# A change to a kernel

A Trainium2 kernel in raw Bass. Each change is traced through the code before it is run; then its result is given, and at the end why.

## The inputs

From the reference program:

~~~python
D_MODEL = 2048
BATCH = 1
SEQ = 256
DEPTH = 1
MIX_WIDTH = D_MODEL
ATTN_WIDTH = MIX_WIDTH // 2
REC_WIDTH = MIX_WIDTH - ATTN_WIDTH
N_ATTN_HEADS = 8
V_HEAD_DIM = ATTN_WIDTH // N_ATTN_HEADS
QK_NOPE_DIM = 128
QK_ROPE_DIM = 64
QK_HEAD_DIM = QK_NOPE_DIM + QK_ROPE_DIM
Q_LORA_RANK = 512
KV_LORA_RANK = 256
ROPE_THETA = 10000.0
Q_BLOCK = 128
N_REC_HEADS = 8
REC_HEAD_DIM = REC_WIDTH // N_REC_HEADS
CONV_WIDTH = 4
LRU_C = 8.0
N_PEER_HEADS = 8
PEER_TOPK = 16
N_KEYS = 128
N_EXPERTS = N_KEYS * N_KEYS
PEER_QUERY_DIM = 256
PEER_HALF = PEER_QUERY_DIM // 2
TOKEN_CHUNK = 128
EPS = 1e-6
OFF_CQ = 0
OFF_CKV = OFF_CQ + Q_LORA_RANK
OFF_KR = OFF_CKV + KV_LORA_RANK
OFF_XR = OFF_KR + QK_ROPE_DIM
OFF_YG = OFF_XR + REC_WIDTH
IN_COLS = OFF_YG + REC_WIDTH
DEPTH_2 = 2
GRID_W = 64
CTX_LEN = 256
D_MLSTM = D_MODEL // 2
N_MLSTM_HEADS = 4
MLSTM_HEAD_DIM = D_MLSTM // N_MLSTM_HEADS
MLSTM_CHUNK = 64
QK_CONV = 3
N_DIR = 2
D_POOL = D_MODEL - D_MLSTM
D_SGU = D_MODEL
def setup_inputs(seed=0):
    out = dict(first_inputs(seed))
    for name, value in second_inputs(seed + 1).items():
        if name != "x":
            out[name + "_2"] = value
    return out
def setup_inputs(seed=0):
    import zlib
    import numpy as np
    out = dict(_drawn_inputs(seed))
    spreads = {}
    factors = {'b_rgate': 4.877,
     'b_igate': 2.826,
     'ffn_norm_g': 7.313,
     'ctx_2': 8.0,
     'c_ctx_2': 6.251,
     'ada_b_2': 5.298,
     'conv_qk_2': 54.424,
     'b_igate_2': 64.0,
     'b_fgate_2': 3.56,
     'mh_norm_g_2': 8.0,
     'pool_scale_2': 8.0,
     'sgu_ln_g_2': 8.0,
     'sgu_ln_b_2': 45.24,
     'b_sp_2': 7.182}
    for name, (base, spread) in spreads.items():
        noise = np.random.default_rng([zlib.crc32(name.encode()), seed]).standard_normal(out[name].shape)
        drawn = base * np.exp(spread * noise) if base else spread * noise
        out[name] = __import__('jax').numpy.asarray(drawn.astype(out[name].dtype))
    for name, factor in factors.items():
        out[name] = (out[name] * factor).astype(out[name].dtype)
    return out
~~~

## The kernel

This version passes the check below. Parts that the changes do not touch are left out, as marked.

~~~python
from contextlib import ExitStack
import numpy as np
import concourse.bass as bass
from concourse import mybir
F32 = mybir.dt.float32
F32R = mybir.dt.float32r
I32 = mybir.dt.int32
U32 = mybir.dt.uint32
ALU = mybir.AluOpType
ACT = mybir.ActivationFunctionType
AX = mybir.AxisListType
P = 128
D = 2048
S = 256
TT = S // P
KD = D // P
EPS, LN_EPS = 1e-6, 1e-5
NH, DN, DR = 8, 128, 64
DQ = DN + DR
ATT = REC = 1024
QL, KVL = 512, 256
RG_C = 8.0
PH, PK, NKEY = 8, 16, 128
MH, MD = 4, 256
GRID_W = 64
POOL_WINDOWS = (2, 4, 8, 16)
PG = 256
SH = 8
ALPHA = 4.0 ** 0.25
NEG = -1.0e30
RING = 4
PIECES = 4
BANKS = 8
ROWS = 10
N_ADA = 3 * D // 512
ROW_LIST = [("u", 0, j) for j in range(P)]
ROW_LIST += [("u", 1, _j) for _j in range(P)]
ROW_LIST += [("v", _tt, _j) for _tt in range(TT) for _j in range(P)]
ROW_AT = {row: n for n, row in enumerate(ROW_LIST)}
FIRST_ROWS, FIRST_PLACES = 18, 6
def row_slot(n):
    return n % FIRST_PLACES if n < FIRST_ROWS else (n - FIRST_ROWS + FIRST_PLACES) % ROWS
ADA_ORDER = tuple(range(24))
ADA_START = (0,)
ADA_ATT = {2 * n - 1: n for n in range(1, 9)}
ADA_OUT = (9, 10)
ADA_PEER = (11, 12, 13, 14)
ADA_POST = (22, 23)
LAT = (("l_q", 0), ("l_q", 1), ("l_k", 0), ("l_k", 1), ("l_g", 0), ("l_v", 0), ("l_v", 1), ("l_u", 0), ("l_u", 1),
       ("l_o", 0), ("l_o", 1), ("l_zp", 0), ("l_zp", 1), ("l_z", 0), ("l_z", 1))
LAT_ADA = {("l_q", 0): 15, ("l_k", 0): 16, ("l_v", 0): 17, ("l_u", 0): 18, ("l_o", 0): 19, ("l_zp", 0): 20,
           ("l_z", 0): 21}
LAT_HEAD = {("l_u", 1): 0, ("l_o", 0): 1, ("l_o", 1): 2, ("l_zp", 0): 3}
LO_POOL = ("l_u", "l_o", "l_zp", "l_z")
COLS = {}
_at = 0
for _name, _n in (("mix_g", 16), ("q_g", 4), ("kv_g", 2), ("attn_g", 8), ("rec_g", 8), ("conv_w", 32),
                  ("conv_b", 8), ("b_rg", 8), ("b_ig", 8), ("lam", 8), ("conv_qk", 48), ("ada_b", 96),
                  ("b_sp", 8), ("cond", 32), ("b_i", 1), ("b_f", 1)):
    COLS[_name] = (_at, _n)
    _at += _n
NCOLS = _at
CONSTS = {}
_at = 0
for _name, _n in (("ident", 128), ("upto", 128), ("zeros", 128), ("from", 128), ("ones", 128), ("iota", 16),
                  ("freq", 32), ("sum4", 2)):
    CONSTS[_name] = (_at, _n)
    _at += _n
NCONSTS = _at
class Plan:
    def __init__(self):
        self.unit, self.slot, self.release, self.loads = {}, {}, [], []
        self.used = self.piece_used = 0
        self.lo = {"dve": 0, "pool": 0}
        self.piece, self.piece_release, self.piece_lo = {}, [], []
    def units(self, name, n):
        for i in range(n):
            self.unit[name, i] = len(self.unit)
    def gemm(self, name, chunks, slots, units, width):
        for c in range(chunks):
            for i in range(units):
                self.unit[name, c * units + i] = len(self.unit)
            for s in range(slots):
                self.slot[name, c, s] = len(self.loads)
                self.loads.append((name, c, s, width))
                if s < slots - 1:
                    self.used += 1
                    self.release.append(("used", self.used))
                else:
                    self.release.append(("unit", self.unit[name, (c + 1) * units - 1]))
# ... lines 91 to 107 left out
    def split_gemm(self, name, chunks, units):
        for c in range(chunks):
            self.split_chunk(name, c, units)
    def turn(self, c):
        self.unit["adaT", c] = len(self.unit)
    def ada(self, chunks):
        for n, c in enumerate(chunks):
            self.gemm(("ada", c), 1, 4, 1, 2048)
            if n:
                self.unit["adaT", chunks[n - 1]] = len(self.unit)
        if chunks:
            self.unit["adaT", chunks[-1]] = len(self.unit)
    def mlstm(self, h):
        for name in ("mb", "ms"):
            for i in (2 * h, 2 * h + 1):
                self.unit[name, i] = len(self.unit)
def make_plan():
    p = Plan()
    p.ada(ADA_START)
    p.units("xT", 8)
    p.gemm("in_q", 1, 4, 2, 2048)
# ... lines 129 to 136 left out
    p.units("qkT", 16)
    for step in range(2 * NH + 2):
        for name, lag in (("score", 0), ("probT", 1), ("pv", 2)):
            if 0 <= step - lag < 2 * NH:
                p.unit[name, step - lag] = len(p.unit)
        if step in ADA_ATT:
            p.ada((ADA_ATT[step],))
    p.units("rec_ss", 1)
    p.units("attT", 4)
    p.gemm("w_out", 4, 4, 2, 2048)
    p.ada(ADA_OUT)
    p.units("fT", 8)
    for c in range(4):
        p.gemm(("pq", c), 1, 4, 4, 2048)
        p.units(("psc", c), TT)
    p.ada(ADA_PEER)
    p.gemm("c_k", 2, 4, 4, 2048)
    p.gemm("c_g", 1, 1, 1, 256)
    p.gemm("c_v", 2, 4, 2, 2048)
    p.units("x2T", 8)
    for step in LAT:
        name, c = step
        if step in LAT_ADA:
            p.gemm(("ada", LAT_ADA[step]), 1, 4, 1, 2048)
        if name == "l_g":
            p.gemm("l_g", 1, 1, 1, 256)
        else:
            p.split_chunk(name, c, 4 if name in ("l_q", "l_k") else 2)
        if step in LAT_ADA:
            p.turn(LAT_ADA[step])
        if step == ("l_u", 0):
            p.units("gT", 1)
            p.mlstm(0)
        if step in LAT_HEAD:
            h = LAT_HEAD[step]
            for i in range(4):
                p.unit["mn", 4 * h + i] = len(p.unit)
            if h + 1 < MH:
                p.mlstm(h + 1)
        if step == ("l_zp", 1):
            p.units("rT", 4)
            p.units("yp", 4)
        if step == ("l_z", 0):
            for i in range(4):
                p.unit["yT", i] = len(p.unit)
# ... lines 182 to 184 left out
    p.split_gemm("w_even", 4, 2)
    p.ada(ADA_POST)
    p.units("x3T", 8)
    p.split_gemm("odd", 12, 2)
# ... lines 189 to 193 left out
def build(nc, t, out):
    plan = make_plan()
    ctx = ExitStack()
    with ctx:
        def sb(name, n, dt=F32):
            return ctx.enter_context(nc.sbuf_tensor(name, [P, n], dt))
        sems = {}
        def sem(name):
            if name not in sems:
                sems[name] = ctx.enter_context(nc.semaphore(name))
            return sems[name]
# ... lines 205 to 207 left out
        X = sb("X", TT * D)
        HT = sb("HT", KD * S)
        XN = sb("XN", TT * D)
        W = sb("W", 22336)
        base = ring_base + 4 * (RING + PIECES) * 2048
        assert nc.sbuf_base == base + 4 * (3 * 4096 + 22336)
        def over(name, words):
            return nc.alloc_sbuf_tensor_at(name, [P, KD * S], F32R, offset=base + 4 * words)\
                .ap().rearrange("p (k s) -> p k s", k=KD)
        HI = over("hi", 4096)
        LO_EVEN = over("lo_even", 12288)
        HI_Y = over("hi_y", 12288 + 16392)
        LO_Y = over("lo_y", 12288 + 10248)
        LO_ODD = over("lo_odd", 8192)
        GATE_W = nc.alloc_sbuf_tensor_at("gate_w", [P, 512], F32R, offset=base + 4 * (12288 + 10248)).ap()
        col = sb("col", NCOLS)
        cst = sb("cst", NCONSTS)
        ada = sb("ada", 2 * 48 * 2)
        stat = sb("stat", 288)
        pos = sb("pos", TT, I32)
        psum = ctx.enter_context(nc.psum_tensor("psum", [P, BANKS * 512], F32))
        def w(at, n):
            return W[:, at:at + n]
        heads_g = w(21144, 2 * DQ)
        trig = w(21568, 2 * TT * 32)
        def column(name, i=0):
            at = COLS[name][0] + i
            return col[:, at:at + 1]
        def column8(name):
            return col[:, COLS[name][0]:COLS[name][0] + 8]
        def const(name, lo=0, hi=None):
            at, n = CONSTS[name]
            return cst[:, at + lo:at + (n if hi is None else hi)]
        def st(at, n=1):
            return stat[:, at:at + n]
        IDENT = const("ident")
        ONES = const("ones")
        CAUSAL = cst[:, CONSTS["zeros"][0]:CONSTS["zeros"][0] + 256]
        FWD_MASK = cst[:, CONSTS["upto"][0]:CONSTS["upto"][0] + 256]
        BWD_MASK = CAUSAL
# ... lines 248 to 252 left out
        XR = w(0, 2072).rearrange("p (j s) -> p j s", j=8)
        GA = w(0, 2048)
        XC = w(2072, 2048)
        xc3 = XC.rearrange("p (j s) -> p j s", j=8)
        RR = w(4120, 2048)
        II = w(6168, 2048)
        YG = w(8216, 2048)
        WG = w(10264, 2048).rearrange("p (g h n) -> p g h n", g=2, h=8)
        TMP = w(10264, 2048)
        CQ = w(12312, 1024).rearrange("p (t n) -> p t n", t=TT)
        CKR = w(13336, 640).rearrange("p (t n) -> p t n", t=TT)
        CQT = w(13976, 1024).rearrange("p (k s) -> p k s", k=4)
        CKVT = w(15000, 512).rearrange("p (k s) -> p k s", k=2)
        QR = w(15512, 3072).rearrange("p (t n) -> p t n", t=TT)
        qr4 = w(15512, 3072).rearrange("p (t h n) -> p t h n", t=TT, h=NH)
        KV = X[:, :].rearrange("p (t n) -> p t n", t=TT)
        kv4 = X[:, :].rearrange("p (t h n) -> p t h n", t=TT, h=NH)
        kr4 = w(18584, 1024).rearrange("p (t h n) -> p t h n", t=TT, h=NH)
        SQ = w(19608, 1536)
        AO = w(12312, 2048).rearrange("p (t n) -> p t n", t=TT)
        SC = w(19608, 512).rearrange("p (b n) -> p b n", b=2)
        PR = w(20120, 512).rearrange("p (b n) -> p b n", b=2)
        PT = w(20632, 512).rearrange("p (b n) -> p b n", b=2)
        MIX = w(15512, 4096).rearrange("p (k s) -> p k s", k=KD)
        QT = HT[:, 0:2048].rearrange("p (h s) -> p h s", h=NH)
        KT = HT[:, 2048:4096].rearrange("p (h s) -> p h s", h=NH)
        QRT = XN[0:DR, 0:2048].rearrange("p (h s) -> p h s", h=NH)
        KRT = XN[0:DR, 2048:4096].rearrange("p (h s) -> p h s", h=NH)
        PQ = w(0, 4096).rearrange("p (k s) -> p k s", k=KD)
        KEYS = w(4096, 2048).rearrange("p (k n) -> p k n", k=KD)
        SS = w(6144, 4096).rearrange("p (t k n) -> p t k n", t=TT, k=16)
        GF = w(10240, 2048)
# ... lines 285 to 287 left out
        TOP = w(10432, 32).rearrange("p (h n) -> p h n", h=2)
        POS = w(10464, 32).bitcast(U32).rearrange("p (h n) -> p h n", h=2)
        HALF_I = w(10496, 64).bitcast(U32)
        HALF_F = w(10560, 64)
        PICK = w(10624, 64)
        CAND = w(10752, 512)
        cand4 = CAND.rearrange("p (h a b) -> p h a b", h=2, a=PK)
        cand3 = CAND.rearrange("p (h c) -> p h c", h=2)
        HOT = w(11264, 1024)
        EARLY_ROWS = nc.alloc_sbuf_tensor_at("early_rows", [P, PIECES * 2048], F32,
                                             offset=ring_base + 4 * RING * 2048).ap()
        ROW = [w(14336, 2048), w(12288, 2048)]
# ... lines 300 to 308 left out
        def row_place(n):
            slot = row_slot(n)
            return ROW[slot], sem(f"row_full{slot}"), 16 * slot_turn[n]
        def row_taken(eng, n):
            eng.wait_ge(sem("row_used"), n + 1)
        EIDX = w(21568, 256).bitcast(I32)
        PGATE = w(21824, 256)
        PACT = w(22080, 256)
        KC2 = w(16392, 2048).rearrange("p (j s) -> p j s", j=8)
        VC = w(18440, 2056).rearrange("p (t h n) -> p t h n", t=TT, h=MH)
        LIF = w(20496, 1024).rearrange("p (g s) -> p g s", g=2)
        QL2 = w(4096, 2048).rearrange("p (j s) -> p j s", j=8)
        KL2 = w(6144, 2048).rearrange("p (j s) -> p j s", j=8)
        VL = w(8192, 2056).rearrange("p (t h n) -> p t h n", t=TT, h=MH)
        DEC = [w(10248, 1024).rearrange("p (k s) -> p k s", k=4),
               w(11272, 1024).rearrange("p (k s) -> p k s", k=4)]
        GROWS = w(12296, 2048).rearrange("p (g s) -> p g s", g=4)
        ZP = w(12296, 2048).rearrange("p (t n) -> p t n", t=TT)
        OG = w(14344, 2048).rearrange("p (t n) -> p t n", t=TT)
        ZT = [w(14344 + 1024 * c, 1024).rearrange("p (t n) -> p t n", t=TT) for c in range(2)]
        UP = XN[:, 0:2048].rearrange("p (t n) -> p t n", t=TT)
        HM = XN[:, 2048:4096].rearrange("p (t n) -> p t n", t=TT)
        POOLW = w(4096, 2048).rearrange("p (k n) -> p k n", k=8)
        RT = w(6144, 2048).rearrange("p (k s) -> p k s", k=8)
        PSC = w(8192, 1024)
        MHG = w(9216, 1024)
        WHOLE_Y = w(4096, 2048).rearrange("p (b n) -> p b n", b=4)
        GBC = w(0, 2048)
        LNB = w(2048, 2048)
        LNG = w(6144, 2048)
        WHOLE = w(8192, 2048).rearrange("p (b n) -> p b n", b=4)
# ... lines 340 to 342 left out
        SLG = w(12288, 2048)
        SLB = w(14336, 2048)
        WSP = w(16384, 1024).rearrange("p (h n) -> p h n", h=SH)
        GBC1 = w(4096, 2048)
        LNG1 = w(17408, 2048)
        LNB1 = w(19456, 2048)
        ada_v = ada[:, :].rearrange("p (l k c) -> p l k c", l=2, k=48)
        POOLC = w(21568, 512)
        cond_s = sb("cond_s", 64)
        ADAROW = sb("adarow", 512)[:, :]
        def bank(key):
            b = plan.unit[key] % BANKS
            return psum[:, 512 * b:512 * b + 512]
        def wait_unit(eng, key):
            u = plan.unit[key]
            eng.wait_ge(sem(f"bank_full{u % BANKS}"), u // BANKS + 1)
        def give(ins, key):
            u = plan.unit[key]
            ins.then_inc(sem(f"bank_free{u % BANKS}"), 1)
        def gave(eng, key):
            u = plan.unit[key]
            eng.wait_ge(sem(f"bank_free{u % BANKS}"), u // BANKS + 1)
        def chain(eng, name):
            count = [0]
            def seq(ins):
                count[0] += 1
                ins.then_inc(sem(name), 1)
                eng.wait_ge(sem(name), count[0])
            return seq
# ... lines 372 to 396 left out
        def _(pool):
            nc.gpsimd.memset(cond_s[:, 32:64], 0.0).then_inc(sem("cond_zero"), 1)
            nc.gpsimd.memset(XR[:, :, 0:3], 0.0).then_inc(sem("padded"), 1)
            for n, (table, tt, j) in enumerate(ROW_LIST):
                if table == "u" and j % 32 == 0:
                    pool.wait_ge(sem(f"idx_ready{tt}"), j // 32 + 1)
                if slot_before[n] is not None:
                    row_taken(pool, slot_before[n])
                elif row_slot(n) == 6:
# ... lines 406 to 416 left out
            def whole_lo(name, hi, lo, whole, units):
                for i in units:
                    n = i // 2
                    pool.wait_ge(sem(name + "_act"), n + 1)
                    nc.gpsimd.tensor_tensor(lo[:, 2 * i:2 * i + 2, :],
                                            whole[:, n % 2, :].rearrange("p (a s) -> p a s", a=2),
                                            hi[:, 2 * i:2 * i + 2, :], ALU.subtract).then_inc(sem(name + "_pool"), 1)
            whole_lo("x2T", HI, LO_EVEN, WHOLE, range(0, 8, 2))
            for name, c in LAT:
                if name in LO_POOL:
                    for j in range(8):
# ... lines 428 to 438 left out
        def _(pe):
            def open_unit(key):
                u = plan.unit[key]
                if u >= BANKS:
                    pe.wait_ge(sem(f"bank_free{u % BANKS}"), u // BANKS)
                return bank(key)
            def close(ins, key):
                ins.then_inc(sem(f"bank_full{plan.unit[key] % BANKS}"), 1)
            def slot_of(name, c, s):
                n = plan.slot[name, c, s]
                pe.wait_ge(sem(f"slot_full{n % RING}"), 16 * (n // RING + 1))
                return ring[:, 2048 * (n % RING):2048 * (n % RING) + 2048]
# ... lines 451 to 465 left out
            def feature_gemm(name, chunks, rhs):
                for c in range(chunks):
                    o = [open_unit((name, 4 * c + m4)) for m4 in range(4)]
                    for s in range(4):
                        sl = slot_of(name, c, s)
                        for kk in range(4):
                            k = 4 * s + kk
                            for m4 in range(4):
                                m = nc.tensor.matmul(o[m4][:, 0:S], sl[:, kk * 512 + m4 * P:kk * 512 + m4 * P + P],
                                                     rhs[:, k, :], start=(k == 0), stop=(k == KD - 1))
                                if k == KD - 1:
                                    close(m, (name, 4 * c + m4))
                        if s < 3:
                            m.then_inc(sem("slot_used"), 1)
            def split_chunk(name, c, hi, lo, features, later=None):
                n_units = 4 if features else 2
                o = [open_unit((name, n_units * c + i)) for i in range(n_units)]
                for j in range(8):
                    n = plan.piece[name, c, j]
                    eng, count = plan.piece_lo[n]
                    pe.wait_ge(sem("lo_" + eng), count)
                    if j == 4 and later is not None:
                        wait_split(later, 4)
                    pc = split[:, 2048 * (n % PIECES):2048 * (n % PIECES) + 2048]
                    for kk in range(2):
                        k = 2 * j + kk
                        whi, wlo = pc[:, 512 * kk:512 * kk + 512], pc[:, 1024 + 512 * kk:1536 + 512 * kk]
                        for i in range(n_units):
# ... lines 494 to 500 left out
                            for b, (lhs, rhs) in enumerate(terms):
                                m = nc.tensor.matmul(dst, lhs, rhs, start=(k == 0 and b == 0),
                                                     stop=(k == KD - 1 and b == 2))
                            if k == KD - 1:
                                close(m, (name, n_units * c + i))
                    if j < 7:
                        m.then_inc(sem("piece_used"), 1)
            def split_gemm(name, chunks, lo):
                for c in range(chunks):
                    split_chunk(name, c, HI, lo, False)
            def ada_chunk(c):
                name = ("ada", c)
                if c == 0:
                    pe.wait_ge(sem("cond_ready"), 1)
# ... lines 515 to 523 left out
            def ada_turn(c):
                pe.wait_ge(sem("adarow_ready"), ADA_ORDER.index(c) + 1)
                o = open_unit(("adaT", c))
                for a in range(4):
                    m = nc.tensor.matmul(o[:, 2 * a:2 * a + 2], ADAROW[:, a * P:(a + 1) * P], const("sum4"),
                                         start=True, stop=True)
                close(m, ("adaT", c))
            def ada_group(chunks):
                for n, c in enumerate(chunks):
                    ada_chunk(c)
                    if n:
                        ada_turn(chunks[n - 1])
                if chunks:
                    ada_turn(chunks[-1])
            def gate_gemm(name, rhs):
                sl = slot_of(name, 0, 0)
                o = open_unit((name, 0))
                for g in range(2):
                    for k in range(KD):
                        m = nc.tensor.matmul(o[0:8, g * S:g * S + S], sl[:, k * 16 + 8 * g:k * 16 + 8 * g + 8],
                                             rhs[:, k, :], start=(k == 0), stop=(k == KD - 1))
                close(m, (name, 0))
            def split_gates(name, lo):
                pe.wait_ge(sem("gate_w_lo"), 1)
                o = open_unit((name, 0))
                for g in range(2):
                    for k in range(KD):
                        a = k * 16 + 8 * g
                        for b, (wt, x_) in enumerate(((GATE_W[:, a:a + 8], HI), (GATE_W[:, a:a + 8], lo),
                                                      (GATE_W[:, 256 + a:264 + a], HI))):
                            m = nc.tensor.matmul(o[0:8, g * S:g * S + S], wt, x_[:, k, :],
                                                 start=(k == 0 and b == 0), stop=(k == KD - 1 and b == 2))
                close(m, (name, 0))
            def transposes(name, tiles, src, first=0):
                for i in range(first, tiles // 2):
                    o = open_unit((name, i))
                    for kk in range(2):
                        for tt in range(TT):
                            m = nc.tensor.transpose(o[:, kk * S + tt * P:kk * S + (tt + 1) * P],
                                                    src(2 * i + kk, tt), IDENT)
                    close(m, (name, i))
            def wait_split(name, n=4):
                pe.wait_ge(sem(name + "_act"), n)
                pe.wait_ge(sem(name + "_pool"), n)
                pe.wait_ge(sem(name + "_dve"), n)
            def wait_T(name):
                pe.wait_ge(sem(name + "_act"), 4)
                pe.wait_ge(sem(name + "_dve"), 4)
            pe.wait_ge(sem("const_loaded"), 16)
            ada_group(ADA_START)
            pe.wait_ge(sem("xn_ready"), TT)
            transposes("xT", KD, lambda k, tt: xn3[:, tt, k * P:(k + 1) * P])
# ... lines 576 to 604 left out
            for step in range(2 * NH + 2):
# ... lines 606 to 629 left out
                if step in ADA_ATT:
                    ada_group((ADA_ATT[step],))
            pe.wait_ge(sem("rec_sq"), 1)
            o = open_unit(("rec_ss", 0))
# ... lines 634 to 640 left out
            token_gemm("w_out", 4, MIX)
            ada_group(ADA_OUT)
            pe.wait_ge(sem("fn_ready"), TT)
            transposes("fT", KD, lambda k, tt: xn3[:, tt, k * P:(k + 1) * P])
            wait_T("fT")
            pe.wait_ge(sem("keys_loaded"), 16)
            for c in range(4):
                feature_gemm(("pq", c), 1, ht)
                pe.wait_ge(sem("pq_ready"), 4 * c + 4)
                for tt in range(TT):
                    o = open_unit((("psc", c), tt))
                    for a in range(4):
                        k = 4 * c + a
                        m = nc.tensor.matmul(o[:, a * P:(a + 1) * P], PQ[:, k, tt * P:(tt + 1) * P], KEYS[:, k, :],
                                             start=True, stop=True)
                    close(m, (("psc", c), tt))
            ada_group(ADA_PEER)
            pe.wait_ge(sem("ctx_ready"), KD)
            feature_gemm("c_k", 2, ht)
            gate_gemm("c_g", ht)
            token_gemm("c_v", 2, ht)
            pe.wait_ge(sem("xlat_ready"), TT)
            transposes("x2T", KD, lambda k, tt: x3[:, tt, k * P:(k + 1) * P])
            ada_chunk(LAT_ADA[LAT[0]])
            wait_split("x2T")
            def latent_chunk(name, c):
                ada = LAT_ADA.get((name, c))
                if ada is not None and (name, c) != LAT[0]:
                    ada_chunk(ada)
                if name == "l_g":
                    split_gates("l_g", LO_EVEN)
                else:
                    split_chunk(name, c, HI, LO_EVEN, name in ("l_q", "l_k"))
                if ada is not None:
                    ada_turn(ada)
            def m_scores(h):
                for n in (2 * h, 2 * h + 1):
# ... lines 678 to 689 left out
            def m_head(h):
                for d in range(2):
                    pe.wait_ge(sem("prob2_ready"), 2 * h + d + 1)
                    for tt in range(TT):
                        key = ("mn", 4 * h + 2 * d + tt)
                        o = open_unit(key)
                        tiles = [0, 1] + ([2, 3] if (tt == 1) == (d == 0) else [2 + tt])
                        for n, kt in enumerate(tiles):
                            v = VC[:, kt, h, :] if kt < 2 else VL[:, kt - 2, h, :]
                            m = nc.tensor.matmul(o[:, 0:MD + 1], DEC[d][:, kt, tt * P:(tt + 1) * P], v,
                                                 start=(n == 0), stop=(n == len(tiles) - 1))
                        close(m, key)
            def gate_rows(name, layer):
                for i in range(4):
                    o = open_unit((name, i))
                    for a in range(4):
                        k = 32 + 4 * i + a
                        m = nc.tensor.matmul(o[:, a * P:(a + 1) * P],
                                             ada_v[:, layer, k, 0:1].to_broadcast([P, P]), IDENT,
                                             start=True, stop=True)
                    close(m, (name, i))
            y_src = lambda k, tt: UP[:, tt, k * P:(k + 1) * P] if k < 8 else HM[:, tt, (k - 8) * P:(k - 7) * P]
            for name, c in LAT[:8]:
                latent_chunk(name, c)
            pe.wait_ge(sem("rows_ready"), 1)
# ... lines 715 to 725 left out
            m_scores(0)
            for name, c in LAT[8:12]:
                latent_chunk(name, c)
                h = LAT_HEAD[name, c]
                m_head(h)
                if h + 1 < MH:
                    m_scores(h + 1)
            latent_chunk("l_zp", 1)
            pe.wait_ge(sem("poolc_loaded"), 16)
            pe.wait_ge(sem("up_ready"), 1)
# ... lines 736 to 745 left out
            for i in range(4):
                tt, pair = i // 2, i % 2
                o = open_unit(("yp", i))
                for a in range(2):
                    g = 2 * pair + a
                    for dd in range(2):
                        m = nc.tensor.matmul(o[:, a * PG:(a + 1) * PG], RT[:, 2 * g + dd, tt * P:(tt + 1) * P],
                                             POOLW[:, 2 * g + dd, :], start=(dd == 0), stop=(dd == 1))
                close(m, ("yp", i))
            latent_chunk("l_z", 0)
            pe.wait_ge(sem("yp_ready"), 1)
            transposes("yT", 8, y_src)
            latent_chunk("l_z", 1)
            pe.wait_ge(sem("ym_ready"), 1)
            transposes("yT", KD, y_src, first=4)
            pe.wait_ge(sem("ada0_ready"), 1)
            gate_rows("gb0", 0)
            wait_split("yT", 2)
            for c in range(4):
                split_chunk("w_even", c, HI_Y, LO_Y, False, later="yT" if c == 0 else None)
            ada_group(ADA_POST)
            pe.wait_ge(sem("x3_ready"), 2 * TT)
            transposes("x3T", KD, lambda k, tt: x3[:, tt, k * P:(k + 1) * P])
            wait_split("x3T")
            split_gemm("odd", 12, LO_ODD)
            pe.wait_ge(sem("wsp_loaded"), 16)
            pe.wait_ge(sem("v3_ready"), TT)
            for i in range(8):
                tt, pair = i // 4, i % 4
                o = open_unit(("sp", i))
                for a in range(2):
# ... lines 777 to 787 left out
        def _(act):
            seq = chain(act, "act_done")
            A = nc.scalar.activation
            def evac_T(name, dst, scale=None, bias=None):
                for i in range(0, 8, 2):
                    wait_unit(act, (name, i))
                    src = bank((name, i))
                    for kk in range(2):
                        k = 2 * i + kk
                        kw = {}
                        if scale is not None:
                            kw["scale"] = scale(k)
                        if bias is not None:
                            kw["bias"] = bias(k)
                        m = A(dst[:, k, :], src[:, kk * S:kk * S + S], ACT.Identity, **kw)
# ... lines 803 to 807 left out
            def split_T(name, scale=None, bias=None, hi=HI, whole=WHOLE, units=range(0, 8, 2)):
                for i in units:
# ... lines 810 to 814 left out
                    for kk in range(2):
                        k = 2 * i + kk
                        kw = {}
                        if scale is not None:
                            kw["scale"] = scale(k)
                        if bias is not None:
                            kw["bias"] = bias(k)
                        m = A(tmp[:, kk * S:kk * S + S], src[:, kk * S:kk * S + S], ACT.Identity, **kw)
# ... lines 823 to 828 left out
            def split_hi(name, c, first=0, last=8):
                for j in range(first, last):
                    n = plan.piece[name, c, j]
                    slot = plan.slot[name, c, j // 2]
                    if j % 2 == 0:
                        act.wait_ge(sem(f"slot_full{slot % RING}"), 16 * (slot // RING + 1))
                    if n >= PIECES:
                        kind, value = plan.piece_release[n - PIECES]
                        if kind == "piece":
                            act.wait_ge(sem("piece_used"), value)
                        else:
                            act.wait_ge(sem(f"bank_full{value % BANKS}"), value // BANKS + 1)
                    at = 2048 * (slot % RING) + 1024 * (j % 2)
                    A(split[:, 2048 * (n % PIECES):2048 * (n % PIECES) + 1024], ring[:, at:at + 1024], ACT.Copy)\
                        .then_inc(sem("hi_ready"), 1)
# ... lines 844 to 848 left out
            def ada_rows(c):
                key = (("ada", c), 0)
                wait_unit(act, key)
                n = ADA_ORDER.index(c)
                if n:
                    wait_unit(act, ("adaT", ADA_ORDER[n - 1]))
                m = A(ADAROW, bank(key), ACT.Copy)
                give(m, key)
                gave(act, key)
                act.sem_inc(sem("adarow_ready"), 1)
            def ada_columns(c):
                key = ("adaT", c)
                wait_unit(act, key)
                l, at = c // N_ADA, 4 * (c % N_ADA)
                for a in range(4):
                    m = A(ada_v[:, l, at + a, :], bank(key)[:, 2 * a:2 * a + 2], ACT.Identity,
                          bias=column("ada_b", 48 * l + at + a))
                    if a < 3:
                        m.then_inc(sem("ada_tiles"), 1)
                give(m, key)
            def ada_group(chunks):
                for n, c in enumerate(chunks):
                    ada_rows(c)
                    if n:
                        ada_columns(chunks[n - 1])
                if chunks:
                    ada_columns(chunks[-1])
            act.wait_ge(sem("cols_loaded"), 16)
            act.wait_ge(sem("cond_zero"), 1)
# ... lines 878 to 881 left out
            act.wait_ge(sem("ada_bias"), 2)
            ada_group(ADA_START)
            evac_T("xT", ht, scale=lambda k: column("mix_g", k))
            for name, n, dst, s0 in (("in_q", QL, CQ, 4), ("in_kv", KVL, CKR, 6)):
# ... lines 886 to 934 left out
            def exps(i):
                nk = P * (i % 2 + 1)
                act.wait_ge(sem("score_ready"), i + 1)
                if i >= 2:
                    wait_unit(act, ("probT", i - 2))
                A(PR[:, i % 2, 0:nk], SC[:, i % 2, 0:nk], ACT.Exp, bias=st(64 + i),
                  accum_out=st(80 + i)).then_inc(sem("prob_ready"), 1)
            def prob_T(i):
                nk = P * (i % 2 + 1)
                wait_unit(act, ("probT", i))
                m = A(PT[:, i % 2, 0:nk], bank(("probT", i))[:, 0:nk], ACT.Copy)
                give(m, ("probT", i))
                gave(act, ("probT", i))
                act.sem_inc(sem("probT_ready"), 1)
            def att_out(i):
                act.wait_ge(sem("recip_ready"), i + 1)
                wait_unit(act, ("pv", i))
                m = A(AO[:, i % 2, (i // 2) * P:(i // 2 + 1) * P], bank(("pv", i))[:, 0:P], ACT.Copy, scale=st(80 + i))
                give(m, ("pv", i))
            for step in range(2 * NH + 2):
# ... lines 955 to 957 left out
                if step in ADA_ATT:
                    ada_group((ADA_ATT[step],))
            for i in (2 * NH - 2, 2 * NH - 1):
                gave(act, ("pv", i))
# ... lines 962 to 968 left out
            act.dma_start(w(4096, 2048), t["keys"]).then_inc(sem("keys_loaded"), 16)
            ada_group(ADA_OUT)
            for tt in range(TT):
                act.wait_ge(sem("x1_ready"), 7 + tt)
# ... lines 973 to 980 left out
                    gave(act, key)
                    act.sem_inc(sem("pq_ready"), 1)
                for tt in range(TT):
                    key = (("psc", c), tt)
                    wait_unit(act, key)
                    m = A(SS[:, tt, 4 * c:4 * c + 4, :], bank(key), ACT.Copy)
                    give(m, key)
                    gave(act, key)
                    act.sem_inc(sem("psc_ready"), 1)
            wait_unit(act, (("pq", 3), 3))
            act.dma_start(HT[:, :], t["ctxT"]).then_inc(sem("ctx_loaded"), 16)
            def gate_exp(tt):
                act.wait_ge(sem("topd_ready"), tt + 1)
                A(PGATE[:, tt * P:(tt + 1) * P], PGATE[:, tt * P:(tt + 1) * P], ACT.Exp).then_inc(sem("tope_ready"), 1)
            gate_exp(0)
            ada_group(ADA_PEER)
            for c in ADA_PEER:
                gave(act, ("adaT", c))
            act.sem_inc(sem("ada0_ready"), 1)
            act.wait_ge(sem("ctx_loaded"), 16)
            for k in range(KD):
                m = A(ht[:, k, :], ht[:, k, :], ACT.Identity, scale=ada_v[:, 0, 16 + k, 1:2], bias=ada_v[:, 0, k, 1:2])
                m.then_inc(sem("ctx_ready"), 1)
            def gate_evac(name, at):
                wait_unit(act, (name, 0))
                o = bank((name, 0))
                seq(A(LIF[0:8, 0, at:at + S], o[0:8, 0:S], ACT.Identity, bias=column("b_i")[0:8, :]))
                m = A(LIF[0:8, 1, at:at + S], o[0:8, S:2 * S], ACT.Identity, bias=column("b_f")[0:8, :])
                give(m, (name, 0))
                gave(act, (name, 0))
            gate_evac("c_g", 0)
            def value_evac(name, dst):
                for i in range(4):
                    c, tt = i // 2, i % 2
                    wait_unit(act, (name, i))
                    m = A(dst[:, tt, 2 * c:2 * c + 2, 0:MD], bank((name, i)).rearrange("p (a s) -> p a s", a=2), ACT.Copy)
                    give(m, (name, i))
                gave(act, (name, 3))
# ... lines 1019 to 1028 left out
            def ln_squares(n, x, junk):
                act.wait_ge(sem("ln_mean"), n)
                for tt in range(TT):
                    if tt:
                        act.wait_ge(sem("ln_squares"), 2 * n - 1)
                    A(junk, x[:, tt, :], ACT.Square, bias=st(280 + tt), accum_out=st(282 + tt))\
                        .then_inc(sem("ln_squares"), 1)
            def value_chunk(c):
                for i in (2 * c, 2 * c + 1):
                    wait_unit(act, ("l_v", i))
                    m = A(VL[:, i % 2, 2 * c:2 * c + 2, 0:MD], bank(("l_v", i)).rearrange("p (a s) -> p a s", a=2),
                          ACT.Copy)
                    give(m, ("l_v", i))
                    gave(act, ("l_v", i))
                if c == 1:
                    act.sem_inc(sem("vl_ready"), 1)
            def lat_evac(dst, name, f, ready):
                def evac(c):
                    for i in (2 * c, 2 * c + 1):
                        wait_unit(act, (name, i))
                        m = A(dst[:, i % 2, 512 * c:512 * c + 512], bank((name, i)), f)
                        give(m, (name, i))
                        gave(act, (name, i))
                    if c == 1:
                        act.sem_inc(sem(ready), 1)
                return evac
            def gate_rows_l(c):
                gate_evac("l_g", S)
                seq(A(GROWS[0:8, 0, :], LIF[0:8, 1, :], ACT.Abs))
                seq(A(GROWS[0:8, 0, :], GROWS[0:8, 0, :], ACT.Exp, scale=-1.0))
                A(GROWS[0:8, 1, :], GROWS[0:8, 0, :], ACT.Ln, bias=1.0).then_inc(sem("fgate_ln"), 1)
            def conv_silu(dst, count):
                act.wait_ge(sem("conv_ready"), count)
                A(dst, dst, ACT.Silu).then_inc(sem("convs_done"), 1)
            def dec_exps(h):
                for n in (2 * h, 2 * h + 1):
                    act.wait_ge(sem("dec_ready"), n + 1)
                    A(DEC[n % 2], DEC[n % 2], ACT.Exp).then_inc(sem("decay_exp"), 1)
            def z_chunk(c):
                for i in (2 * c, 2 * c + 1):
                    wait_unit(act, ("l_z", i))
                    if i == 0:
                        act.wait_ge(sem("og_used"), 1)
                    m = A(ZT[c][:, i % 2, :], bank(("l_z", i)), ACT.Silu)
                    give(m, ("l_z", i))
                    gave(act, ("l_z", i))
                act.sem_inc(sem("zt_ready"), 1)
            def latent_hi(name, c, evac=None):
                at = LAT.index((name, c))
                before = LAT_ADA.get(LAT[at - 1]) if at else None
                if name == "l_g":
                    slot = plan.slot["l_g", 0, 0]
                    act.wait_ge(sem(f"slot_full{slot % RING}"), 16 * (slot // RING + 1))
                    A(GATE_W[:, 0:256], ring[:, 2048 * (slot % RING):2048 * (slot % RING) + 256], ACT.Copy)\
                        .then_inc(sem("gate_w_hi"), 1)
                else:
                    split_hi(name, c, 0, 4)
                if before is not None:
                    ada_columns(before)
                if evac is not None:
                    evac(LAT[at - 1][1])
                if (name, c) in LAT_ADA:
                    ada_rows(LAT_ADA[name, c])
                if name != "l_g":
                    split_hi(name, c, 4, 8)
            l_u = lat_evac(UP, "l_u", ACT.Copy, "up_ready")
            l_o = lat_evac(OG, "l_o", ACT.Sigmoid, "og_ready")
            l_zp = lat_evac(ZP, "l_zp", ACT.Silu, "zp_ready")
            latent_hi("l_q", 0)
            latent_hi("l_q", 1)
            latent_hi("l_k", 0)
            conv_silu(QL2, 16)
            latent_hi("l_k", 1)
            latent_hi("l_g", 0)
            latent_hi("l_v", 0)
            gate_rows_l(0)
            conv_silu(KL2, 24)
            latent_hi("l_v", 1, value_chunk)
            latent_hi("l_u", 0, value_chunk)
            act.wait_ge(sem("guard_sum"), 1)
            A(GROWS[0:8, 0:2, 0:S], GROWS[0:8, 0:2, S:2 * S], ACT.Exp, scale=-1.0).then_inc(sem("rows_ready"), 1)
            latent_hi("l_u", 1, l_u)
            dec_exps(0)
            l_u(1)
            latent_hi("l_o", 0)
            dec_exps(1)
            l_o(0)
            latent_hi("l_o", 1)
            dec_exps(2)
            l_o(1)
            latent_hi("l_zp", 0)
            dec_exps(3)
            wait_unit(act, ("ms", 7))
# ... lines 1122 to 1124 left out
            act.dma_start(PSC, t["pool_s"].to_broadcast([P, 1024])).then_inc(sem("psc_loaded"), 16)
            l_zp(0)
            latent_hi("l_zp", 1)
            l_zp(1)
            for i in range(4):
                wait_unit(act, ("rT", i))
# ... lines 1131 to 1133 left out
                act.sem_inc(sem("rT_ready"), 1)
            latent_hi("l_z", 0)
            latent_hi("l_z", 1, z_chunk)
            split_T("yT", hi=HI_Y, whole=WHOLE_Y, units=(0, 2))
            z_chunk(1)
# ... lines 1139 to 1150 left out
            ln_squares(1, x3, w(12328, 2048))
            ada_group(ADA_POST)
            for c in (20, 21) + ADA_POST:
                gave(act, ("adaT", c))
            act.sem_inc(sem("ada1_ready"), 1)
            act.wait_ge(sem("x3_ready"), 2 * TT)
# ... lines 1157 to 1197 left out
        def _(dve):
            seq = chain(dve, "dve_done")
            V = nc.vector
            TS, STT, TT_ = V.tensor_scalar, V.scalar_tensor_tensor, V.tensor_tensor
            def rstd(dst, src, n, eps):
                m = dst.shape[1]
                v, t_, y = st(240, m), st(248, m), st(256, m)
                seq(TS(v, src, 1.0 / n, eps, ALU.mult, ALU.add))
                seq(V.tensor_single_scalar(y.bitcast(I32), v.bitcast(I32), 1, ALU.logical_shift_right))
                seq(TS(y.bitcast(I32), y.bitcast(I32), -1.0, 1597463007.0, ALU.mult, ALU.add))
                seq(TS(v, v, -0.5, None, ALU.mult))
                for step in range(3):
                    seq(TT_(t_, y, y, ALU.mult))
                    seq(TT_(t_, t_, v, ALU.mult))
                    seq(STT(y if step < 2 else dst, t_, 1.5, y, ALU.add, ALU.mult))
            def evac_T(name, dst, scale=None, bias=None):
                for i in range(1, 8, 2):
                    wait_unit(dve, (name, i))
                    src = bank((name, i))
                    for kk in range(2):
                        k = 2 * i + kk
                        part = src[:, kk * S:kk * S + S]
                        if bias is not None:
                            m = TS(dst[:, k, :], part, scale(k), bias(k), ALU.mult, ALU.add)
                        elif scale is not None:
                            m = TS(dst[:, k, :], part, scale(k), None, ALU.mult)
                        else:
# ... lines 1225 to 1230 left out
            def split_T(name, lo, scale=None, bias=None, hi=HI, whole=WHOLE, units=range(1, 8, 2)):
                for i in units:
# ... lines 1233 to 1235 left out
                    for kk in range(2):
                        k = 2 * i + kk
                        part, o = src[:, kk * S:kk * S + S], tmp[:, kk * S:kk * S + S]
                        if scale is not None:
                            m = TS(o, part, scale(k), bias(k), ALU.mult, ALU.add)
                        else:
# ... lines 1242 to 1250 left out
            def split_lo(name, c, first=0, last=8):
                for j in range(first, last):
                    n = plan.piece[name, c, j]
                    slot = plan.slot[name, c, j // 2]
                    dve.wait_ge(sem("hi_ready"), n + 1)
                    at = 2048 * (slot % RING) + 1024 * (j % 2)
                    to = 2048 * (n % PIECES)
                    TT_(split[:, to + 1024:to + 2048], ring[:, at:at + 1024], split[:, to:to + 1024], ALU.subtract)\
                        .then_inc(sem("lo_dve"), 1)
# ... lines 1260 to 1277 left out
            MAGIC = 12582912.0
# ... lines 1279 to 1336 left out
            def wide(ap, n):
                return ap.unsqueeze(2).to_broadcast([P, NH, n])
            def over_heads(ap, n):
                return ap.unsqueeze(1).to_broadcast([P, NH, n])
            def rotate(z, tt):
                c, s = over_heads(cos[:, tt, :], 32), over_heads(sin[:, tt, :], 32)
                a, b = z[:, :, 0:32], z[:, :, 32:64]
                TT_(tmp[0], a, c, ALU.mult).then_inc(sem("rot"), 1)
                TT_(tmp[1], b, s, ALU.mult).then_inc(sem("rot"), 1)
                TT_(tmp[2], a, s, ALU.mult).then_inc(sem("rot"), 1)
                seq(TT_(tmp[3], b, c, ALU.mult))
                seq(TT_(a, tmp[0], tmp[1], ALU.subtract))
                seq(TT_(b, tmp[2], tmp[3], ALU.add))
# ... lines 1350 to 1456 left out
            def post(ins):
                issued[0] += 1
                ins.then_inc(sem("top_done"), 1)
                return issued[0]
# ... lines 1461 to 1508 left out
            def gates(tt):
                pg = PGATE[:, tt * P:(tt + 1) * P].rearrange("p (h n) -> p h n", h=PH)
                dve.wait_ge(sem("tope_ready"), tt + 1)
                seq(V.tensor_reduce(st(96, 8), pg, AX.X, ALU.add))
                seq(V.reciprocal(st(96, 8), st(96, 8)))
                seq(TT_(pg, pg, st(96, 8).unsqueeze(2).to_broadcast([P, PH, PK]), ALU.mult))
            def dots(tt, first, last):
                for j in range(first, last):
                    row, full, value = row_place(ROW_AT["u", tt, j])
                    dve.wait_ge(full, value)
                    c = tt * P + j
                    V.tensor_tensor_reduce(out=row, in0=row, in1=xn3[:, tt, :], scale=1.0,
                                           scalar=0.0, op0=ALU.mult, op1=ALU.add, accum_out=PACT[:, c:c + 1])\
                        .then_inc(sem("row_used"), 1)
            def dots_done(n):
                dve.wait_ge(sem("row_used"), n)
                dve.sem_inc(sem("dots_ready"), 1)
            def conv_unit(name, i, dst, c0):
                wait_unit(dve, (name, i))
                x_, y = bank((name, i))[:, 0:S], dst[:, i, :]
                seq(TS(y, x_, column("conv_qk", 16 + c0 + i), None, ALU.mult))
                seq(STT(y[:, 1:S], x_[:, 0:S - 1], column("conv_qk", c0 + i), y[:, 1:S], ALU.mult, ALU.add))
                m = STT(y[:, 0:S - 1], x_[:, 1:S], column("conv_qk", 32 + c0 + i), y[:, 0:S - 1], ALU.mult, ALU.add)
                give(m, (name, i))
                gave(dve, (name, i))
                dve.sem_inc(sem("conv_ready"), 1)
# ... lines 1535 to 1554 left out
            for tt in range(TT):
# ... lines 1556 to 1566 left out
                dve.sem_inc(sem("xlat_ready"), 1)
            dve.wait_ge(sem("ada0_ready"), 1)
            split_T("x2T", LO_EVEN, scale=lambda k: ada_v[:, 0, 16 + k, 0:1], bias=lambda k: ada_v[:, 0, k, 0:1])
            def lo_and_conv(name, c, units):
                split_lo(name, c, 0, 3)
                for args in units[0:2]:
                    conv_unit(*args)
                split_lo(name, c, 3, 5)
                for args in units[2:4]:
                    conv_unit(*args)
                split_lo(name, c, 5, 8)
            split_lo("l_q", 0)
            lo_and_conv("l_q", 1, [("l_q", i, QL2, 0) for i in range(4)])
            lo_and_conv("l_k", 0, [("l_q", i, QL2, 0) for i in range(4, 8)])
# ... lines 1581 to 1626 left out
            def key_scale(h, d, kt):
                at = 104 + 16 * kt + 8 * d + 4 * d + h
                return stat[:, at:at + 1]
            def guard(h, d, tt):
                at = 104 + 64 + 16 * tt + 8 * d + 4 * d + h
                return stat[:, at:at + 1]
# ... lines 1633 to 1700 left out
            def heads(ap):
                return ap.rearrange("p (h n) -> p h n", h=MH)
            def all_of(ap, n):
                return ap.unsqueeze(2).to_broadcast([P, MH, n])
# ... lines 1705 to 1760 left out
            def ln_means():
                seq(V.tensor_reduce(st(280, 2), st(264, 8).rearrange("p (t c) -> p t c", t=2), AX.X, ALU.add))
                TS(st(280, 2), st(280, 2), -1.0 / D, None, ALU.mult).then_inc(sem("ln_mean"), 1)
                ln[0] += 1
                dve.wait_ge(sem("ln_mean"), ln[0])
            def ln_deviations():
                dve.wait_ge(sem("ln_squares"), 2 * ln[0])
                rstd(st(282, 2), st(282, 2), D, LN_EPS)
# ... lines 1769 to 1805 left out
def column_major(v):
    return v.reshape(-1, P).T
def slots(w_, width, per):
    k, n = w_.shape
    tiles = k // P
    a = w_.reshape(tiles // per, per, P, n // width, width).transpose(3, 0, 2, 1, 4)
    return np.ascontiguousarray(a).reshape(n // width, tiles // per, P, per * width)
# ... lines 1813 to 1815 left out
    after = np.where(p[:, None] >= p[None, :], 0.0, NEG)
# ... lines 1817 to 1828 left out
def kernel(**i):
# ... lines 1830 to 1871 left out
    def on_rows(v):
        col_ = np.zeros((P, 1), np.float32)
        col_[0:8, 0] = v.reshape(8)
        return col_
# ... lines 1876 to 1886 left out
    t = {k[3:]: nc.dram_tensor(k, v.shape, mybir.dt.from_np(v.dtype), kind="ExternalInput").ap()
# ... lines 1888 to 1890 left out
    out = nc.dram_tensor("out", (S, D), F32, kind="ExternalOutput").ap()
# ... lines 1892 to 1894 left out
~~~

## The check

Each version is built for the chip and then run in the instruction-level simulator with its race detector on. The run must end, and the outputs must be finite and agree with the reference within bounds. A version can fail by a data race, a semaphore race, a deadlock, NaN or inf, wrong values, a read of memory that it has not written, or a refusal by the build. The simulator fills memory that was never written with NaN and refuses most reads of bytes that still belong to an earlier tile.

## Change 1, to the kernel above

~~~diff
--- before.py
+++ after.py
@@ -44,12 +44,11 @@
 ADA_START = (0,)
 ADA_ATT = {2 * n - 1: n for n in range(1, 9)}
 ADA_OUT = (9, 10)
-ADA_PEER = (11, 12, 13, 14)
 ADA_POST = (22, 23)
 LAT = (("l_q", 0), ("l_q", 1), ("l_k", 0), ("l_k", 1), ("l_g", 0), ("l_v", 0), ("l_v", 1), ("l_u", 0), ("l_u", 1),
        ("l_o", 0), ("l_o", 1), ("l_zp", 0), ("l_zp", 1), ("l_z", 0), ("l_z", 1))
-LAT_ADA = {("l_q", 0): 15, ("l_k", 0): 16, ("l_v", 0): 17, ("l_u", 0): 18, ("l_o", 0): 19, ("l_zp", 0): 20,
-           ("l_z", 0): 21}
+LAT_ADA = {("l_q", 0): 11, ("l_q", 1): 12, ("l_k", 0): 13, ("l_k", 1): 14, ("l_v", 0): 15, ("l_v", 1): 16,
+           ("l_u", 0): 17, ("l_o", 0): 18, ("l_o", 1): 19, ("l_zp", 0): 20, ("l_z", 0): 21}
 LAT_HEAD = {("l_u", 1): 0, ("l_o", 0): 1, ("l_o", 1): 2, ("l_zp", 0): 3}
 LO_POOL = ("l_u", "l_o", "l_zp", "l_z")
 COLS = {}
@@ -149,7 +148,6 @@
     for c in range(4):
         p.gemm(("pq", c), 1, 4, 4, 2048)
         p.units(("psc", c), TT)
-    p.ada(ADA_PEER)
     p.gemm("c_k", 2, 4, 4, 2048)
     p.gemm("c_g", 1, 1, 1, 256)
     p.gemm("c_v", 2, 4, 2, 2048)
@@ -654,7 +652,6 @@
                         m = nc.tensor.matmul(o[:, a * P:(a + 1) * P], PQ[:, k, tt * P:(tt + 1) * P], KEYS[:, k, :],
                                              start=True, stop=True)
                     close(m, (("psc", c), tt))
-            ada_group(ADA_PEER)
             pe.wait_ge(sem("ctx_ready"), KD)
             feature_gemm("c_k", 2, ht)
             gate_gemm("c_g", ht)
@@ -758,7 +755,7 @@
             latent_chunk("l_z", 1)
             pe.wait_ge(sem("ym_ready"), 1)
             transposes("yT", KD, y_src, first=4)
-            pe.wait_ge(sem("ada0_ready"), 1)
+            pe.wait_ge(sem("gate0_ready"), 1)
             gate_rows("gb0", 0)
             wait_split("yT", 2)
             for c in range(4):
@@ -993,8 +990,7 @@
                 act.wait_ge(sem("topd_ready"), tt + 1)
                 A(PGATE[:, tt * P:(tt + 1) * P], PGATE[:, tt * P:(tt + 1) * P], ACT.Exp).then_inc(sem("tope_ready"), 1)
             gate_exp(0)
-            ada_group(ADA_PEER)
-            for c in ADA_PEER:
+            for c in ADA_OUT:
                 gave(act, ("adaT", c))
             act.sem_inc(sem("ada0_ready"), 1)
             act.wait_ge(sem("ctx_loaded"), 16)
@@ -1076,6 +1072,9 @@
             def latent_hi(name, c, evac=None):
                 at = LAT.index((name, c))
                 before = LAT_ADA.get(LAT[at - 1]) if at else None
+                early = at and LAT[at - 1] in LAT_HEAD
+                if before is not None and early:
+                    ada_columns(before)
                 if name == "l_g":
                     slot = plan.slot["l_g", 0, 0]
                     act.wait_ge(sem(f"slot_full{slot % RING}"), 16 * (slot // RING + 1))
@@ -1083,7 +1082,7 @@
                         .then_inc(sem("gate_w_hi"), 1)
                 else:
                     split_hi(name, c, 0, 4)
-                if before is not None:
+                if before is not None and not early:
                     ada_columns(before)
                 if evac is not None:
                     evac(LAT[at - 1][1])
@@ -1091,11 +1090,15 @@
                     ada_rows(LAT_ADA[name, c])
                 if name != "l_g":
                     split_hi(name, c, 4, 8)
+            def gate_columns():
+                gave(act, ("adaT", 11))
+                act.sem_inc(sem("gate0_ready"), 1)
             l_u = lat_evac(UP, "l_u", ACT.Copy, "up_ready")
             l_o = lat_evac(OG, "l_o", ACT.Sigmoid, "og_ready")
             l_zp = lat_evac(ZP, "l_zp", ACT.Silu, "zp_ready")
             latent_hi("l_q", 0)
             latent_hi("l_q", 1)
+            gate_columns()
             latent_hi("l_k", 0)
             conv_silu(QL2, 16)
             latent_hi("l_k", 1)
~~~

### Trace

1. The diff, in order:
 - `ADA_PEER` goes; `LAT_ADA` now carries chunks 11 to 21 on eleven of the fifteen latent steps (12, 14, 16 and 19 sit on steps that had none).
 - The plan drops `p.ada(ADA_PEER)`, so PSUM unit numbers and load numbers shift from `c_k` on.
 - PE drops `ada_group(ADA_PEER)`; before `gate_rows("gb0", 0)` it waits `gate0_ready` in place of `ada0_ready`.
 - ACT drops `ada_group(ADA_PEER)`; `ada0_ready` follows `gave` of adaT 9 and 10.
 - `latent_hi` runs `ada_columns(before)` first when the previous step is in `LAT_HEAD`.
 - `gate_columns` waits adaT 11, increments `gate0_ready`, and is called after `latent_hi("l_q", 1)`.

2. Chunk order. `ada_rows` waits adaT of `ADA_ORDER[n - 1]`, and PE waits `adarow_ready` for index + 1. Along LAT the chunks are l_q0 11, l_q1 12, l_k0 13, l_k1 14, l_v0 15, l_v1 16, l_u0 17, l_o0 18, l_o1 19, l_zp0 20, l_z0 21. After 0, 1..8, 9, 10 and before 22, 23 this stays ascending with no gap. ADAROW is rewritten only after the preceding turn has filled its bank.

3. Is all of `ada_v` that `ada0_ready` guards written? `N_ADA` is 12, and chunk c fills layer c//12, tiles 4(c%12)..+3. The context pass and x2T read layer 0, tiles 0..31, hence chunks 0..7, written in `ADA_START` and `ADA_ATT`. Chunks 9 and 10 come later on the same ACT queue, strict FIFO per the Trainium skill (TensorE page), and their `give` sits on the last activation. The `gave` waits run on semaphores whose increments are chained by `open_unit`. The shorter wait list covers tiles 0..43.

4. Tiles 44..47 belong to chunk 11. Reader: `k = 32 + 4 * i + a` in `gate_rows`, layer 0. Writer: `ada_columns(11)` inside `latent_hi("l_q", 1)`, where `before` is 11 and `early` is false because (l_q,0) is not in `LAT_HEAD`. Next comes `gave(act, ("adaT", 11))`, then `gate0_ready`. PE waits for it before opening gb0, so this read has its own ordering.

5. Layer 1: chunks 12 to 19 are now written later, and 20 and 21 keep their steps. `ada1_ready` still follows `gave` for 20, 21, 22, 23 on the FIFO, so 12..19 are covered. Writes to layer 1 do not touch the layer 0 bytes PE reads.

6. Plan against PE issue order. The plan places ada gemm, chunk, turn, then heads, per step. `latent_chunk` does `ada_chunk`, split, `ada_turn`, then `m_head` and `m_scores`; chunk 11 is issued before `wait_split`, and no unit falls between. The orders agree. The bodies of `ada_chunk` and `split_chunk` are partly left out.

7. Context side after the removal: c_k0 has psc2 eight units back, c_k2..c_k5 have pq3 0..3, c_k6 has psc3 0. ACT gives all of those before its ctx DMA or in the psc loop. No wait there now depends on the removed chunks.

8. Could banks deadlock in the latent chain? Number ada11 as 0: l_q0..3 are 1..4, adaT11 5, ada12 6, l_q4..7 7..10, adaT12 11, ada13 12, l_k0..3 13..16, adaT13 17, ada14 18, l_k4..7 19..22, adaT14 23, l_g 24, ada15 25, l_v0,1 26,27, adaT15 28, ada16 29, l_v2,3 30,31, adaT16 32, ada17 33, l_u0,1 34,35, adaT17 36.
 - l_q1: units 7..10 need units -1, 0, 1, 2. The last two are l_q0 and l_q1, freed by `conv_unit` after `split_lo(name, c, 0, 3)`. Those three pieces need only ACT's `split_hi(…, 0, 4)`, whose slots load once PE has consumed ada12, and ada12 needs only x2T 6. Piece 4 comes after PE opens. No cycle.
 - l_k0: 13..16 need adaT11, ada12, l_q4, l_q5; the columns are done in l_q1 and the convolutions follow the first three pieces. ada13 needs l_q3, freed during l_q1.
 - l_k1: units 19..22 need adaT12, ada13, l_k0, l_k1; the columns of 12 are issued in `latent_hi("l_k", 0)`.

9. l_v0 differs: unit 27 needs unit 19, l_k4, before PE's first piece. The DVE lines that convolve l_k4..7 are left out. ACT's `conv_silu(KL2, 24)` needs them before l_v1's high halves. In the `lo_and_conv` shape they come after three pieces, enough for units 27 and 28. Whether DVE uses that shape in l_v0 is not printed, so this stays a residual risk, not a finding.

10. l_v1 onward: ada16 needs l_k6, l_v2 needs l_k7, l_v3 needs adaT14 (columns issued in `latent_hi("l_g", 0)`), adaT16 needs l_g, given by `gate_evac`. l_u0 and l_u1 need l_v0 and l_v1, given in `latent_hi("l_v", 1)`. ms0 needs adaT16, given in `latent_hi("l_u", 0)`.

11. Why `early` matters: with adaT18 at u, the mn units are u+1..u+4 and mlstm(2) is u+5..u+8, so `("ms", 5)` needs adaT18's bank. Chunk 19's four loads now fill the four-slot ring before l_o1's. ACT's `split_hi("l_o", 1, 0, 4)` would wait for PE to consume ada19, which PE reaches only after `m_scores(2)`. Would that be a cycle? The early branch issues `ada_columns(18)` before `split_hi`, with `l_o(0)` already evacuated and `dec_exps(1)` issued. PE produced adaT18 before `m_head(1)`, so the cycle is cut.

12. l_zp0 after l_o1 is alike: columns(19) come first, after `l_o(1)`. adaT19 needs mn7, and l_o2, l_o3 need mn5, mn6. The head 1 positions now match those the unchanged steps have around heads 0 and 2 (ada, chunk, turn right after mn and scores), though `head_out` is partly left out. At l_zp1 the columns of 20 also come early; `l_zp(0)` already required that chunk's PE work, and the turn precedes `m_head(3)`.

13. Python details: `at and …` is 0 for the first step, harmless; `before` is then None. `gate0_ready` is made on demand by `sem`. No operand kinds are new, and no tile grows.

14. Weighing: order, banks, slots and the new semaphore all close on printed lines, bar the l_k4 convolution placement and `head_out`. The riskiest new access is PE's read of tiles 44..47, closed by `gave(act, ("adaT", 11))` ahead of `gate0_ready`; the riskiest wait is `("ms", 5)` on adaT18, closed by the early `ada_columns(before)`. The forecast is a pass, with a deadlock in the unseen DVE order as the main alternative.

Verdict before the run: it passes the check (chance of passing: 85 in 100).

### Result

The version passed the check. It also gave the right result on a Trainium2 chip.

## Why change 1 passed

A near version deadlocked:

~~~text
DeadlockException: Deadlock detected!
simulate(): machine quiescent with 33 timeline(s) still parked — deadlock:
  core 0 I-10665: parked on SemWait { wait: SyncWait { sync_type: semaphore, id: 102, ant_name: Some("slot_full1"), wait_mode: sem_ge_imm, wait_value: Some(800), wait_reg: None }, receive_overhead_ns: 4 }
  core 0 I-14882: parked on SemWait { wait: SyncWait { sync_type: semaphore, id: 233, ant_name: Some("decay_exp"), wait_mode: sem_ge_imm, wait_value: Some(5), wait_reg: None }, receive_overhead_ns: 11 }
[cut]
~~~

From that version to this one:

~~~diff
--- before.py
+++ after.py
@@ -1073,4 +1073,7 @@
                 at = LAT.index((name, c))
                 before = LAT_ADA.get(LAT[at - 1]) if at else None
+                early = at and LAT[at - 1] in LAT_HEAD
+                if before is not None and early:
+                    ada_columns(before)
                 if name == "l_g":
                     slot = plan.slot["l_g", 0, 0]
@@ -1080,5 +1083,5 @@
                 else:
                     split_hi(name, c, 0, 4)
-                if before is not None:
+                if before is not None and not early:
                     ada_columns(before)
                 if evac is not None:
~~~

The weakest place was the l_o pair. Chunk 19 now stands on `("l_o", 1)`, so its four loads fill the `RING = 4` slots ahead of that chunk's weights.

In the near version `ada_columns(18)` came after `split_hi("l_o", 1, 0, 4)`. That call waits on `slot_full` until PE frees chunk 19's slots. PE reaches chunk 19 only after `m_scores(2)`. With adaT18 as unit u, mn 4..7 are u+1..u+4, mb 4 and 5 are u+5 and u+6, ms 4 and 5 are u+7 and u+8. So `("ms", 5)` needs adaT18's bank, and `ada_columns(18)` frees it: a cycle.

The message fits. `slot_full1` at 800 is load 197, since 16 · (197 // 4 + 1) = 800; it is likely ACT's wait for l_o 1, though no engine is named. `decay_exp` at 5 needs `dec_exps(2)`, which ACT issues after `latent_hi("l_o", 1)`.

The rule is the code's own: `open_unit` waits for `bank_free`, and a slot reloads only after its release. `if before is not None and early:` gives the bank back before the slot wait. In the starting kernel l_o 1 carried no ada chunk, so its loads directly followed l_o 0's and needed nothing beyond `m_scores(2)`.

The trace in hindsight. Step 11 decided it: it traced `("ms", 5)` to adaT18's bank, chunk 19's loads to a full ring, and the cut to the early `ada_columns(18)`. The near run's deadlock matches that cycle. 

Recounted: units 0 to 36 in steps 8 to 10, the eight-back partners in steps 7 and 12, and tiles 44..47 for chunk 11 all hold.

Step 9 rested on the left-out DVE order around l_k 4..7, and step 12 on `head_out`. The pass settles both for the simulator, and the chip run gave the right result too. Load 197 cannot be counted from the printed plan, because `make_plan` is partly left out.

To carry over. When a streamed chunk is moved ahead of another on a shared ring, check that the engine waiting for the later chunk's slots has first freed every PSUM bank that this engine itself has to free and that the consumer must open before it reaches the moved chunk.
